# A change to a kernel

A Trainium2 kernel in raw Bass. Each change is traced through the code before it is run; then its result is given, and at the end why.

## The inputs

From the reference program:

~~~python
D_MODEL = 2048
BATCH = 1
SEQ = 256
DEPTH = 1
DEC_BATCH = 8
DEC_SEQ = 4
PAST_LEN = 2048
PAGE_SIZE = 128
CONV_WIDTH = D_MODEL // 2
CONV_K = 3
POOL_WIDTH = D_MODEL // 2
POOL_WINDOWS = (2, 4, 8, 16)
N_POOL_GROUPS = 4
POOL_GROUP = POOL_WIDTH // N_POOL_GROUPS
POOL_STATE = 15
CHUNK = 128
GMLP_WIDTH = D_MODEL // 2
GMLP_HEAD = 128
GMLP_HEADS = GMLP_WIDTH // GMLP_HEAD
N_BRANCH = 3
IN_COLS = 3 * CONV_WIDTH + POOL_WIDTH + 2 * GMLP_WIDTH + N_BRANCH * D_MODEL
N_GROUPS_MOE = 4
EXP_PER_GROUP = 4
N_EXPERTS = N_GROUPS_MOE * EXP_PER_GROUP
TOP_K = 2
D_FF_EXPERT = D_MODEL // 4
EPS = 1e-6
kernel_name = 'hybrid_conv_pool_gmlp_hmoe_step'
_drawn_inputs = setup_inputs
def setup_inputs(seed: int = 0) -> dict:
    key = jax.random.key(seed)
    ks = jax.random.split(key, 32)
    f32 = jnp.float32
    def nrm(k, shape, scale=1.0):
        return jax.random.normal(k, shape, f32) * scale
    D = D_MODEL
    return {
        'x_prompt': nrm(ks[0], (BATCH, SEQ, D)),
        'x_sample': nrm(ks[1], (DEC_BATCH, DEC_SEQ, D)),
        'c_prompt': nrm(ks[2], (BATCH, D)),
        'c_sample': nrm(ks[3], (DEC_BATCH, D)),
        'state_conv': nrm(ks[4], (DEPTH, DEC_BATCH, CONV_K - 1, CONV_WIDTH)),
        'state_pool': nrm(ks[5], (DEPTH, DEC_BATCH, POOL_STATE, POOL_WIDTH)),
        'w_ada': nrm(ks[6], (DEPTH, D, 6 * D), 0.2 * D ** -0.5),
        'b_ada': nrm(ks[7], (DEPTH, 6 * D), 0.01),
        'g_norm1': 1.0 + nrm(ks[8], (DEPTH, D), 0.05),
        'w_in': nrm(ks[9], (DEPTH, D, IN_COLS), D ** -0.5),
        'conv_w': nrm(ks[10], (DEPTH, CONV_K, CONV_WIDTH), CONV_K ** -0.5),
        'pool_w': nrm(ks[11], (DEPTH, N_POOL_GROUPS, POOL_GROUP, POOL_GROUP), POOL_GROUP ** -0.5),
        'pool_scale': 1.0 + nrm(ks[12], (DEPTH, POOL_WIDTH), 0.1),
        'g_v': 1.0 + nrm(ks[13], (DEPTH, GMLP_WIDTH), 0.05),
        'w_s': nrm(ks[14], (DEPTH, GMLP_HEADS, CHUNK, CHUNK), CHUNK ** -0.5),
        'b_s': 1.0 + nrm(ks[15], (DEPTH, GMLP_HEADS, CHUNK), 0.1),
        'w_br': nrm(ks[16], (DEPTH, N_BRANCH, CONV_WIDTH, D), CONV_WIDTH ** -0.5),
        'w_o': nrm(ks[17], (DEPTH, D, D), D ** -0.5),
        'g_norm2': 1.0 + nrm(ks[18], (DEPTH, D), 0.05),
        'w_rg': nrm(ks[19], (DEPTH, D, N_GROUPS_MOE), D ** -0.5),
        'b_rg': nrm(ks[20], (DEPTH, N_GROUPS_MOE), 0.01),
        'w_re': nrm(ks[21], (DEPTH, D, N_EXPERTS), D ** -0.5),
        'b_re': nrm(ks[22], (DEPTH, N_EXPERTS), 0.01),
        'w_gate': nrm(ks[23], (DEPTH, N_EXPERTS, D, D_FF_EXPERT), D ** -0.5),
        'w_up': nrm(ks[24], (DEPTH, N_EXPERTS, D, D_FF_EXPERT), D ** -0.5),
        'w_down': nrm(ks[25], (DEPTH, N_EXPERTS, D_FF_EXPERT, D), D_FF_EXPERT ** -0.5),
        'g_final': 1.0 + nrm(ks[26], (D,), 0.05),
    }
def setup_inputs(seed=0):
    import zlib
    import numpy as np
    out = dict(_drawn_inputs(seed))
    spreads = {}
    factors = {'b_ada': 2.971,
     'pool_scale': 4.403,
     'b_s': 4.389,
     'g_norm2': 4.323,
     'b_rg': 8.0,
     'b_re': 8.0}
    for name, (base, spread) in spreads.items():
        noise = np.random.default_rng([zlib.crc32(name.encode()), seed]).standard_normal(out[name].shape)
        drawn = base * np.exp(spread * noise) if base else spread * noise
        out[name] = __import__('jax').numpy.asarray(drawn.astype(out[name].dtype))
    for name, factor in factors.items():
        out[name] = (out[name] * factor).astype(out[name].dtype)
    return out
~~~

## The kernel

This version passes the check below. Parts that the changes do not touch are left out, as marked.

~~~python
from contextlib import ExitStack
import concourse.bass as bass
from concourse import mybir
from concourse.bass import ds
F32 = mybir.dt.float32
F32R = mybir.dt.float32r
I32 = mybir.dt.int32
ALU = mybir.AluOpType
ACT = mybir.ActivationFunctionType
AX_X = mybir.AxisListType.X
P = 128
D = 2048
KT = D // P
TP = 256
NB, NL = 8, 4
# ... lines 16 to 18 left out
NSEQ = 1 + NB
W = D // 2
WT = W // P
NPAR = 4
PST = 15
HALF = 8
NSPL = 3
NE, EPG, NG = 16, 4, 4
NR = NG + NE
FF = D // 4
FT = FF // P
CAP = 64
# ... lines 31 to 35 left out
ADA1_BLOCKS = 8
ADA_CHUNKS = 4
MIX_TILES = 48
MIX_RING = 6
# ... lines 40 to 45 left out
C_BADA, C_G1, C_G2, C_GF, C_GV, C_PS, C_CW = 0, 96, 112, 128, 144, 152, 160
N_PAR = 184
SH1, SC1, GT1, SH2, SC2, GT2 = (KT * i for i in range(6))
class Tally:
# ... lines 50 to 56 left out
    def link(self, ins):
        ins.then_inc(self.sem, 1)
        self.after()
    def after(self):
        if self.at is None:
# ... lines 62 to 66 left out
def build(nc, x_in, c_in, conv_in, pool_in, par_in, inv_in, w_ada, w_mix, w_gt, w_br, w_o, pool_w, w_s, b_s,
          w_r, b_r, w_gate, w_up, w_down, y_out, conv_out, pool_out, v_out):
    ctx = ExitStack()
    with ctx:
# ... lines 71 to 88 left out
        o_h = o_s + 2 * NSPL * HALF * P * 4 + 2 * KB
# ... lines 90 to 98 left out
        merged, = region(o_m, o_s, ("merged", [P, KT, T], F32))
# ... lines 100 to 110 left out
        wh, wl = region(o_s, o_h, ("wh", [P, NSPL, HALF, P], F32R), ("wl", [P, NSPL, HALF, P], F32R))
        hh, hl = region(o_h, o_y, ("hh", [P, KT, T], F32R), ("hl", [P, KT, T], F32R))
        mh, ml = region(o_h, o_y, ("mh", [P, KT, T], F32R), ("ml", [P, KT, T], F32R))
        proj, = region(o_y, o_p, ("proj", [P, MIX_TILES, T], F32))
        ysp, = region(o_y, o_p, ("ysp", [P, MIX_TILES, T], F32R))
        xa, sq1 = region(o_y, o_p, ("xa", [P, KT, T], F32), ("sq1", [P, KT, T], F32))
# ... lines 117 to 123 left out
        xg, hid, sg = region(o_y + 2 * KT * T * 4, o_p, ("xg", [P, KT, EPG * CAP], F32), ("hid", [P, FT, CAP], F32),
                             ("sg", [P, FT, CAP], F32))
        sT = [sT0, sT1]
        lasting = (
# ... lines 128 to 134 stand in the diff
        o_q = o_p + sum((size(shape) + 31) // 32 * 32 for _, shape, _ in lasting)
        cT, part = region(o_q, o_end, ("cT", [P, KT, 32], F32), ("part", [P, 512], F32))
        o_q2 = o_q + 4 * KB
        a1, a2, v_var, v_rs, v_t = region(
            o_q2, o_end, ("a1", [P, KT, NSEQ], F32), ("a2", [P, KT, NSEQ], F32), ("v_var", [P, T], F32),
# ... lines 140 to 143 left out
        oh, gc, tlo_b = region(o_q, o_end, ("oh", [P, 3, EPG * CAP], F32R), ("gc", [P, 3, EPG, CAP], F32),
# ... lines 145 to 150 left out
        bank = [ctx.enter_context(nc.psum_tensor(f"bank{k}", [P, 512], F32)) for k in range(8)]
# ... lines 152 to 168 left out
        gath_done, tr_done, st_done, scat_done, moe_used = (
            sem(n) for n in ("gath_done", "tr_done", "st_done", "scat_done", "moe_used"))
        sq_ready, std_ready, part_ready, hh_ready, hi_ready = (
            sem(n) for n in ("sq_ready", "std_ready", "part_ready", "hh_ready", "hi_ready"))
        hp_ready = sem("hp_ready")
        tile_saved = sem("tile_saved")
        yb_ready, vtok_a, sig_ready, mh_ready, thi_ready, exp_ready, lgp_ready = (
            sem(n) for n in ("yb_ready", "vtok_a", "sig_ready", "mh_ready", "thi_ready", "exp_ready", "lgp_ready"))
        xg_a, gu_saved, sg_ready, st_ready, ye_a = (
            sem(n) for n in ("xg_a", "gu_saved", "sg_ready", "st_ready", "ye_a"))
        dch, var_ready, mod_ready, h_ready, hl_ready, lo_ready, rs_ready = (
            sem(n) for n in ("dch", "var_ready", "mod_ready", "h_ready", "hl_ready", "lo_ready", "rs_ready"))
        vn_ready, vtok_d, yc_ready, merged_ready, ml_ready, x1_ready, tlo_ready = (
            sem(n) for n in ("vn_ready", "vtok_d", "yc_ready", "merged_ready", "ml_ready", "x1_ready", "tlo_ready"))
        exp_in, mk_ready, rounds_ready, oh_ready, gc_ready, xg_d, hid_ready, ye_d, acc_ready, round_ready, y_ready = (
            sem(n) for n in ("exp_in", "mk_ready", "rounds_ready", "oh_ready", "gc_ready", "xg_d", "hid_ready",
# ... lines 185 to 188 left out
        def mix_unit(it, k):
            if k >= 2 * MIX_RING:
                it, k = it + 1, k - 2 * MIX_RING
            s, h = k // 2, k % 2
            return (mixw[s][:, HALF * h:HALF * (h + 1), :], mix_loaded[s], it * 16 + 16, it * (2 * MIX_RING) + k, k % NSPL)
        def gate_unit(ot, k):
# ... lines 195 to 197 left out
            if k < 6:
                return (mixw[k // 2][:, HALF * (k % 2):HALF * (k % 2 + 1), :], mix_loaded[k // 2],
                        ot * 16 + 16 * (MIX_IT + 1), u, k % NSPL)
            return brw[:, HALF * (k - 6):HALF * (k - 5), :], br_loaded, ot * 16 + 16, u, k % NSPL
        def wo_unit(v, k):
            if k >= 6:
                v, k = v + 1, k - 6
            s, h = k // 2, k % 2
            return (mixw[s][:, HALF * h:HALF * (h + 1), :], mix_loaded[s], v * 16 + 16 * (MIX_IT + KT + 1),
                    v * 6 + (WO_BASE + k), k % NSPL)
        def mix_then_gates(it, k):
            return mix_unit(it, k) if it < MIX_IT - 1 or k < 2 * MIX_RING else gate_unit(0, k - 2 * MIX_RING)
        def gates_then_wo(ot, k):
            return gate_unit(ot, k) if ot < KT - 1 or k < GATE_HALVES else wo_unit(0, k - GATE_HALVES)
        from_one = {"tensor": (ada_sel, tr_done, gath_done, st_done), "scalar": (part_ready, st_ready, ye_a), "vector": (mod_ready, merged_ready, hid_ready, acc_ready, ye_d)}
        def slot_uses(k):
            return 16 * (ADA1_BLOCKS // 2) if k < 8 else 0
        block = ctx.enter_context(nc.Block())
        @block.sync
        def _(sp):
            sp.dma_start(xa[:], x_in).then_inc(x_loaded, 16)
            sp.dma_start(cT[:], c_in).then_inc(c_loaded, 16)
            sp.dma_start(par[:], par_in).then_inc(par_loaded, 16)
# ... lines 221 to 224 left out
            for k in range(8):
                sp.dma_start(ring8[k][:], ada_src(slice(KT * P * (k // 4), KT * P * (k // 4) + 512), k % 4))\
                    .then_inc(slot_loaded[k], 16)
            with sp.Fori(0, 3) as it:
                for k in range(8):
                    sp.wait_ge(ada_used, it * 8 + (k + 1))
                    sp.dma_start(ring8[k][:], ada_src(ds(it * 512 + (512 + KT * P * (k // 4)), 512), k % 4))\
# ... lines 232 to 247 left out
            with sp.Fori(1, MIX_IT) as it:
                for k in range(MIX_RING):
                    sp.wait_ge(lo_ready, it * 12 + (2 * k + 2 - 12))
                    sp.dma_start(mixw[k][:], w_mix[ds(it * MIX_RING + k, 1)].rearrange("a p k c -> p (a k) c"))\
                        .then_inc(mix_loaded[k], 16)
            def gate_load(ot, n, at_value):
                sp.wait_ge(lo_ready, at_value)
                sp.dma_start(mixw[n][:], w_gt[ds(ot * 3 + n, 1)].rearrange("a p k c -> p (a k) c"))\
                    .then_inc(mix_loaded[n], 16)
            def br_load(ot):
                sp.wait_ge(lo_ready, ot * GATE_HALVES + MIX_HALVES)
                sp.dma_start(brw[:], w_br[ds(ot, 1)].rearrange("a p k c -> p (a k) c")).then_inc(br_loaded, 16)
            def ada_load(ot, j):
                sp.wait_ge(ada_used, ot * 4 + (32 + j - 1))
                sp.dma_start(adaw[j % 2][:], ada_src(ds(ot * 512 + ADA1_BLOCKS * 512, 512), j))\
# ... lines 263 to 269 left out
            with sp.Fori(0, KT - 1) as ot:
# ... lines 271 to 279 left out
            def wo_load(v, s):
                sp.wait_ge(lo_ready, v * 6 + (WO_BASE + 2 * s + 2 - 6))
                sp.dma_start(mixw[s][:], w_o[ds(v * 3 + s, 1)].rearrange("a p k c -> p (a k) c"))\
# ... lines 283 to 286 left out
            def expert_load(n, c):
                k = (c + 3) % 12
                e = ds(n, 1)
# ... lines 290 to 299 left out
            sp.wait_ge(merged_ready, KT + 1)
            sp.dma_start(x1[:], x_in).then_inc(x1_loaded, 16)
            sp.wait_ge(ml_ready, 4)
            for c in (3, 4):
                expert_load(0, c)
            with sp.Fori(1, 5) as v:
# ... lines 306 to 312 left out
            with sp.Fori(1, NE) as n:
# ... lines 314 to 317 left out
            rounds = sp.value_load(rnd[0:1, 0:1], min_val=1, max_val=-(-T // CAP))
            with sp.If(rounds > 1):
                with sp.Fori(1, rounds) as r:
                    with sp.Fori(0, NE) as n:
                        for c in range(12):
                            sp.wait_ge(moe_used, r * (12 * NE) + n * 12 + (c + 1 - 12))
# ... lines 324 to 334 left out
        def _(gp):
# ... lines 336 to 350 left out
            gp.iota(w4[:], [[-1, 4]], base=4, channel_multiplier=0, allow_small_or_imprecise_dtypes=True)
            gp.iota(iota[:], [[1, CAP]], base=0, channel_multiplier=0,
# ... lines 353 to 362 left out
            for f in range(WT):
                cg, hc, bg, p_t = (proj[:, 4 * f + k, :] for k in range(4))
                zs = zzs[:, f]
                cw = [par[:, C_CW + 3 * f + k:C_CW + 3 * f + k + 1] for k in range(3)]
# ... lines 367 to 381 left out
                gp.tensor_tensor(yl, bg, yh.bitcast(F32), ALU.subtract).then_inc(ya_ready, 1)
# ... lines 383 to 409 left out
                chain.link(gp.tensor_tensor(p_t[:, 0:TP], mean[:, 16:NPP], pp[:, 16:NPP], ALU.subtract))
                gp.tensor_tensor(p_s, mean_s[:, :, 16:20], ps_[:, :, 16:20], ALU.subtract).then_inc(d_ready, 1)
# ... lines 412 to 417 left out
            for f in range(WT):
# ... lines 419 to 422 left out
                gp.tensor_tensor(ysp[:, 4 * f + 2, :], proj[:, 4 * f + 2, :],
                                 ysp[:, 4 * f + 3, :].bitcast(F32), ALU.subtract).then_inc(ybs_ready, 1)
            gp.wait_ge(v_stored, 16)
            gp.wait_ge(vtr_done, 6)
            for f in range(WT):
# ... lines 428 to 430 left out
                gp.tensor_tensor(ysp[:, 5 * WT + f, :], proj[:, 5 * WT + f, :],
                                 ysp[:, 4 * WT + f, :].bitcast(F32), ALU.subtract).then_inc(ycs_ready, 1)
# ... lines 433 to 439 left out
            gp.wait_ge(ada_sel, ADA1_BLOCKS + KT + 1)
# ... lines 441 to 445 left out
            gp.tensor_tensor(hs, x1[:, :, TP:T], v_rs[:, TP:T].unsqueeze(1).broadcast_to([P, KT, TS]), ALU.mult)\
                .then_inc(hs_ready, 1)
            hs4 = hs.rearrange("p f (b l) -> p f b l", l=NL)
            for k, by in enumerate((a2[:], mod[:, SH2:SH2 + KT, :])):
                gp.wait_ge(hs_ready, k + 1)
                gp.tensor_tensor(hs4, hs4, by[:, :, 1:NSEQ].unsqueeze(3).broadcast_to([P, KT, NB, NL]),
                                 (ALU.mult, ALU.add)[k]).then_inc(hs_ready, 1)
            for u in range(1, 12, 2):
# ... lines 454 to 459 left out
                for f in (0, 256):
                    f0 = 512 * q + f
                    last = gp.tensor_tensor(rest_rows(t_, f0, 256), piece[:, f:f + 256],
                                            thi[0:n, t_, f0:f0 + 256].bitcast(F32), ALU.subtract)
# ... lines 464 to 474 left out
            for f in range(3, KT, 4):
                chain.link(gp.tensor_scalar(h2[:, f, :], x1[:, f, :], par[:, C_GF + f:C_GF + f + 1], 0.0, ALU.mult, ALU.add))
# ... lines 477 to 480 left out
        def _(act):
# ... lines 482 to 485 left out
            def split_hi(unit):
                src, loaded, value, u, b = unit
                act.wait_ge(loaded, value)
                act.wait_ge(w_used, u + 1)
                act.activation(wh[:, b], src, ACT.Copy).then_inc(hi_ready, 1)
# ... lines 491 to 493 left out
            def save_part(n):
                act.wait_ge(ada_used, n * 4 + 4)
                act.wait_ge(ada_sel, n + 1)
                act.activation(part[:], bank[6][:], ACT.Copy).then_inc(part_ready, 1)
            def modulate(x, a, shift, q, n):
                act.wait_ge(h_ready, n)
                for f in (4 * q, 4 * q + 2):
                    last = act.activation(x[:, f, 0:TP], x[:, f, 0:TP], ACT.Identity, scale=a[:, f, 0:1],
                                          bias=mod[:, shift + f, 0:1])
                last.then_inc(hp_ready, 1)
            act.wait_ge(x_loaded, 16)
# ... lines 505 to 513 stand in the diff
            for k in range(NSPL):
                split_hi(mix_unit(0, k))
            def mix_step(it, s, unit):
                split_hi(unit(it, 2 * s + 3))
                act.wait_ge(w_used, it * 12 + (2 * s + 2 + NSPL))
                act.activation(proj[:, ds(it * MIX_RING + s, 1), :].rearrange("p a t -> p (a t)"),
                               bank[s][:, 0:T], ACT.Copy).then_inc(tile_saved, 1)
                split_hi(unit(it, 2 * s + 4))
            with act.Fori(0, MIX_IT - 1) as it:
                for s in range(MIX_RING):
                    mix_step(it, s, mix_unit)
            def save_vtok(u):
# ... lines 526 to 528 left out
                act.activation(vtok[0:n, tt, 512 * half_:512 * half_ + 512], bank[6 + half_][0:n, :], ACT.Copy)\
                    .then_inc(vtok_a, 1)
            for s in range(MIX_RING):
                mix_step(MIX_IT - 1, s, mix_then_gates)
                if s == 0:
                    for f in range(WT):
                        act.wait_ge(pool_mm, f + 1)
                        act.activation(proj[:, 4 * f + 2, :], bank[6 + f % 2][:, 0:T], ACT.Copy,
                                       scale=par[:, C_PS + f:C_PS + f + 1]).then_inc(yb_ready, 1)
                    act.wait_ge(d_ready, WT)
                    for k in range(2):
                        act.wait_ge(pst_stored[k], 16 * WT // 2)
                    act.wait_ge(conv_stored, 16)
                    act.activation(vsq[:], proj[:, 4 * WT:5 * WT, :], ACT.Square).then_inc(sq_ready, 1)
                if s == 1:
# ... lines 544 to 549 stand in the diff
                    act.wait_ge(w_used, ot * GATE_HALVES + (MIX_HALVES + 2 * n + 2 + NSPL))
                    act.wait_ge(merged_ready, ot + 1)
                    act.activation(sig[:, n, :], bank[n][:, 0:T], ACT.Sigmoid).then_inc(sig_ready, 1)
                    split_hi(unit(ot, 2 * n + 4))
                save_part(ot + ADA1_BLOCKS)
                for k in (9, 10, 11):
                    split_hi(unit(ot, k))
# ... lines 557 to 565 stand in the diff
            for k in range(3, 8):
                split_hi(wo_unit(4, k))
            root(3)
            for f in range(KT):
                act.wait_ge(h_ready, 4 + f + 1)
                act.activation(h2[:, f, 0:TP], h2[:, f, 0:TP], ACT.Identity, bias=mod[:, SH2 + f, 0:1])\
                    .then_inc(hp_ready, 1)
            act.wait_ge(logit_sums, 1)
            act.activation(lgp[:], bank[1][:, 0:T], ACT.Copy).then_inc(lgp_ready, 1)
            def take(u):
# ... lines 576 to 579 left out
                if u % 2 == 0:
                    last = act.activation(thi[0:n, t_, 512 * q:512 * q + 512], b[0:n, :], ACT.Copy)
                else:
                    if u >= 5:
                        act.wait_ge(tlp_ready, u - 3)
                    last = act.activation(ye[0:n, 512 * (u // 2 % 2):512 * (u // 2 % 2) + 512], b[0:n, :], ACT.Copy)
# ... lines 586 to 592 left out
            def experts(i):
                for q in range(4):
                    act.wait_ge(gath_done, i * 8 + (2 * q + 1) + 1)
                    act.activation(xg[:, 4 * q:4 * q + 2, :],
                                   bank[4].rearrange("p (a n) -> p a n", a=2) if q % 2 == 0 else
                                   bank[6].rearrange("p (a n) -> p a n", a=2), ACT.Copy).then_inc(xg_a, 1)
                for e in range(EPG):
                    m1 = i * EPG + (e + 1)
                    act.wait_ge(moe_used, m1 * 12 - 4)
                    act.wait_ge(tr_done, i * EPG + e + 1)
                    act.activation(gus[:], bank[0][:], ACT.Copy).then_inc(gu_saved, 1)
                    act.wait_ge(st_done, m1 + 1)
                    act.activation(sT[e % 2][:], bank[0][:, 0:T], ACT.Copy).then_inc(st_ready, 1)
                    act.wait_ge(tr_done, m1 + 1)
                    act.wait_ge(hid_ready, i * EPG + e + 1)
                    act.activation(sg[:], bank[1].rearrange("p (f c) -> p f c", f=FT)[:, :, 0:CAP], ACT.Silu)\
                        .then_inc(sg_ready, 1)
                    act.wait_ge(moe_used, m1 * 12)
                    act.activation(ye[:, 0:512], bank[2][:], ACT.Copy).then_inc(ye_a, 1)
            act.wait_ge(rounds_ready, 1)
            rounds = act.value_load(rnd[0:1, 0:1], min_val=1, max_val=-(-T // CAP))
            with act.Fori(0, rounds) as r:
                with act.Fori(0, NG) as g:
                    experts(r * NG + g)
            for j in range(8):
                act.wait_ge(acc_ready, rounds * (8 * NE) + (j + 2))
# ... lines 619 to 622 left out
        def _(dve):
# ... lines 624 to 627 left out
            def tt(out, a, b, op):
                return dve.tensor_tensor(out, a, b, op)
            def split_lo(unit):
                src, _, _, u, b = unit
                dve.wait_ge(hi_ready, u + 1)
                tt(wl[:, b], src, wh[:, b].bitcast(F32), ALU.subtract).then_inc(lo_ready, 1)
# ... lines 634 to 643 left out
            def seqs(ap):
                return ap[:, 1:NSEQ].unsqueeze(2).broadcast_to([P, NB, NL])
            def save_mod(n, chunk):
                dve.wait_ge(ada_sel, n + 1 + 1)
# ... lines 648 to 657 stand in the diff
                    return ap[:, :, 1:NSEQ].unsqueeze(3).broadcast_to([P, 4, NB, NL])
                xs = x[:, sl, TP:T].rearrange("p f (b l) -> p f b l", l=NL)
                chain.link(tt(xs, xs, seqs4(a[:, sl, :]), ALU.mult))
                for f in (4 * q + 1, 4 * q + 3):
                    dve.tensor_scalar(x[:, f, 0:TP], x[:, f, 0:TP], a[:, f, 0:1], mod[:, shift + f, 0:1], ALU.mult, ALU.add)
                tt(xs, xs, seqs4(mod[:, shift + 4 * q:shift + 4 * q + 4, :]), ALU.add).then_inc(h_ready, 1)
            dve.wait_ge(sums_done, 1)
# ... lines 665 to 682 stand in the diff
                for k in range(3, 15):
                    split_lo(mix_unit(it, k))
            for s in range(MIX_RING):
                for k in (2 * s + 3, 2 * s + 4):
                    split_lo(mix_then_gates(MIX_IT - 1, k))
                if s == 1:
                    dve.wait_ge(sums_done, 2)
                    rsqrt(bank[7][:, 0:T], W, 2)
                    for f in range(WT):
                        v = proj[:, 4 * WT + f, :]
                        dve.scalar_tensor_tensor(v, v, par[:, C_GV + f:C_GV + f + 1], v_rs[:], ALU.mult, ALU.mult)\
# ... lines 694 to 699 left out
            for h in range(WT):
                dve.wait_ge(mix_mm, h + 1)
                b = bank[4 + h % 4]
                u = proj[:, 5 * WT + h, :]
                tt(b[:, 0:TP].rearrange("p (n t) -> p n t", n=2), b[:, 0:TP].rearrange("p (n t) -> p n t", n=2),
                   bs[:, h, :].unsqueeze(1).broadcast_to([P, 2, P]), ALU.add)
# ... lines 706 to 711 stand in the diff
                    split_lo(unit(ot, k))
                br0 = ot * GATE_HALVES + (MIX_HALVES + 6 + NSPL)
                dst = merged[:, ds(ot, 1), :].rearrange("p a t -> p (a t)")
                dve.wait_ge(sig_ready, ot * 3 + (3 + 3))
                dve.wait_ge(w_used, br0 + 1)
                tt(gt[:, 0, :], bank[3][:, 0:T], sig[:, 0, :], ALU.mult)
                split_lo(unit(ot, 10))
                dve.wait_ge(w_used, br0 + 2)
# ... lines 720 to 725 stand in the diff
                tt(dst, dst, gt[:, 0, :], ALU.add).then_inc(merged_ready, 1)
            with dve.Fori(0, KT - 1) as ot:
                chain.loop(ot, 3)
# ... lines 729 to 738 stand in the diff
                dst = x1[:, o1, :].rearrange("p a t -> p (a t)")
                dve.wait_ge(w_used, v * 6 + (WO_BASE + 2 * s + 2 + NSPL))
                dve.scalar_tensor_tensor(dst[:, 0:TP], bank[s][:, 0:TP], gate1[:, 0:1], dst[:, 0:TP], ALU.mult, ALU.add)
                dve.wait_ge(x1_ready, v * 3 + (s + 3))
# ... lines 743 to 745 left out
            with dve.Fori(0, 4) as v:
                chain.loop(v, 3)
                for s in range(3):
                    for k in (2 * s + 3, 2 * s + 4):
                        split_lo(wo_unit(v, k))
                    save_x1(v, s)
            chain.end(4)
            for s in range(3):
                for k in (2 * s + 3, 2 * s + 4)[:1 if s == 2 else 2]:
# ... lines 755 to 761 stand in the diff
            for f in range(KT):
                dve.scalar_tensor_tensor(h2[:, f, 0:TP], x1[:, f, 0:TP], a2[:, f, 0:1], v_rs[:, 0:TP], ALU.mult,
                                         ALU.mult).then_inc(h_ready, 1)
            def rest(u):
# ... lines 766 to 768 left out
                for f in (0, 256):
                    f0 = 512 * q + f
                    last = tt(rest_rows(t_, f0, 256), bank[2 + u % 6][0:n, f:f + 256],
                              thi[0:n, t_, f0:f0 + 256].bitcast(F32), ALU.subtract)
# ... lines 773 to 782 left out
            def wide(ap, n):
                return ap.broadcast_to([P, 3, n])
            def reduce(out, src, op):
                chain.link(dve.tensor_reduce(out, src, AX_X, op))
            def top_of(src, m, eq, one, w):
                reduce(col(m), src, ALU.max)
                chain.link(tt(col(eq, 4), src, wide(col(m), 4), ALU.is_equal))
                chain.link(tt(col(eq, 4), col(eq, 4), w4[:].unsqueeze(1).broadcast_to([P, 3, 4]), ALU.mult))
                reduce(col(w), col(eq, 4), ALU.max)
                chain.link(tt(col(one, 4), col(eq, 4), wide(col(w), 4), ALU.is_equal))
            G_MAX, EQ, OHG, FIRST, SEL, M1, OH1, M2, OH2 = 0, 1, 5, 9, 10, 14, 15, 19, 20
            top_of(lg[:, :, 0:4], G_MAX, EQ, OHG, FIRST)
            chain.link(tt(col(26, 4), lg[:, :, 0:4], wide(col(G_MAX), 4), ALU.subtract))
            by_group = mk[:].rearrange("p t (g j) -> p t g j", g=NG)
            def spread(dst, four):
                dve_ = dst.rearrange("p t (g j) -> p t g j", g=NG)
                return tt(dve_, col(OHG, 4).unsqueeze(3).broadcast_to([P, 3, NG, EPG]),
                          four.unsqueeze(2).broadcast_to([P, 3, NG, EPG]), ALU.mult)
            chain.link(tt(by_group, lg[:, :, 4:20].rearrange("p t (g j) -> p t g j", g=NG),
                          col(OHG, 4).unsqueeze(3).broadcast_to([P, 3, NG, EPG]), ALU.mult))
# ... lines 803 to 806 left out
            tt(col(30), col(M2), col(M1), ALU.subtract).then_inc(exp_in, 1)
# ... lines 808 to 817 left out
            chain.link(tt(col(OH1, 4), col(OH1, 4), col(OH2, 4), ALU.add))
            chain.link(tt(col(OHG, 4), col(OHG, 4), valid[:].unsqueeze(2).broadcast_to([P, 3, 4]), ALU.mult))
            spread(mk[:], col(OH1, 4)).then_inc(mk_ready, 1)
            chain.link(spread(cb[:], col(EQ, 4)))
# ... lines 822 to 830 stand in the diff
            chain.link(dve.tensor_reduce(sc[:, 0, 0:1], sc[:, 0, 8:8 + NE], AX_X, ALU.max))
            chain.link(tt(sc[:, 0, 1:6], sc[:, 0, 0:1].broadcast_to([P, 5]), sc[:, 0, 1:6], ALU.is_gt))
            chain.link(dve.tensor_reduce(sc[:, 0, 6:7], sc[:, 0, 1:6], AX_X, ALU.add))
            dve.tensor_copy(rnd[:, 0:1], sc[:, 0, 6:7]).then_inc(rounds_ready, 1)
            rest(8)
            rest(10)
            def save_scat(j, total):
                dve.wait_ge(scat_done, total + (j + 1))
                b = 4 + 2 * (j % 2)
                for h in range(2):
                    last = tt(smp(scaled[:, j % 2, h, :]), smp(bank[b + h][:, TP:T]), seqs(mod[:, GT2 + 8 * h + j, :]), ALU.mult)
                last.then_inc(dch, 1)
                for h in range(2):
                    f = 8 * h + j
                    dve.scalar_tensor_tensor(x1[:, f, 0:TP], bank[b + h][:, 0:TP], mod[:, GT2 + f, 0:1], x1[:, f, 0:TP],
                                             ALU.mult, ALU.add)
                chain.after()
                tt(x1[:].rearrange("p (h j) t -> p h j t", h=2)[:, :, j, TP:T],
                   x1[:].rearrange("p (h j) t -> p h j t", h=2)[:, :, j, TP:T], scaled[:, j % 2], ALU.add).then_inc(acc_ready, 1)
# ... lines 850 to 859 stand in the diff
                   cb[:, :, four].unsqueeze(3).broadcast_to([P, 3, EPG, CAP]), ALU.mult).then_inc(gc_ready, 1)
                for q in range(4):
                    dve.wait_ge(gath_done, i * 8 + (2 * q + 2) + 1)
                    dve.tensor_copy(xg[:, 4 * q + 2:4 * q + 4, :],
# ... lines 864 to 874 stand in the diff
            rounds = dve.value_load(rnd[0:1, 0:1], min_val=1, max_val=-(-T // CAP))
            with dve.Fori(0, rounds) as r:
                with dve.Fori(0, NG) as g:
                    experts(r * NG + g, g)
                dve.tensor_scalar(rk[:], rk[:], -float(CAP), None, ALU.add).then_inc(round_ready, 1)
                dve.wait_ge(round_ready, r + 1)
            chain.loop(rounds, 8 * EPG * NG)
            for j in range(8):
                save_scat(j, rounds * (8 * NE))
# ... lines 884 to 886 left out
            for q in range(4):
                for f in range(4 * q, 4 * q + 3):
                    last = dve.scalar_tensor_tensor(h2[:, f, :], x1[:, f, :], par[:, C_GF + f:C_GF + f + 1], v_rs[:],
# ... lines 890 to 892 left out
        def _(pe):
# ... lines 894 to 911 left out
            def ada_select(n):
                pe.wait_ge(part_ready, n + 1 + 1)
                pe.wait_ge(mod_ready, n + 1)
                for c in range(4):
                    last = mm(bank[7][:, NSEQ * c:NSEQ * c + NSEQ], part[:, P * c:P * c + P], sel[:, 0:NSEQ], start=True, stop=True)
# ... lines 917 to 920 left out
            with pe.Fori(0, ADA1_BLOCKS // 2) as it:
                for b in range(2):
                    n = it * 2 + b
                    pe.wait_ge(part_ready, n + 1)
                    for j in range(ADA_CHUNKS):
                        ada_chunk(ring8[4 * b + j], j, slot_loaded[4 * b + j], it * 16 + 16)
                    ada_select(n)
            def half(unit, b, hi, lo, first, start, stop):
                _, _, _, u, s = unit
                pe.wait_ge(lo_ready, u + 1)
                for k in range(HALF):
                    out = bank[b][:, 0:T]
                    mm(out, wh[:, s, k, :], hi[:, first + k, :], start=start and k == 0, stop=False)
                    mm(out, wh[:, s, k, :], lo[:, first + k, :], start=False, stop=False)
                    last = mm(out, wl[:, s, k, :], hi[:, first + k, :], start=False, stop=stop and k == HALF - 1)
                last.then_inc(w_used, 1)
            def tile(unit_of, it, k, b, hi, lo):
                half(unit_of(it, k), b, hi, lo, 0, True, False)
                half(unit_of(it, k + 1), b, hi, lo, HALF, False, True)
            def mix_tile(it, s):
                pe.wait_ge(tile_saved, it * MIX_RING + (s + 1))
                pe.wait_ge(hl_ready, 2)
                half(mix_unit(it, 2 * s), s, hh, hl, 0, True, False)
                pe.wait_ge(hl_ready, 4)
                half(mix_unit(it, 2 * s + 1), s, hh, hl, HALF, False, True)
            with pe.Fori(0, MIX_IT - 1) as it:
                for s in range(MIX_RING):
                    mix_tile(it, s)
# ... lines 949 to 989 left out
            def branch(ot, n):
                pe.wait_ge([ya_ready, ybs_ready, ycs_ready][n], [WT, 2 * WT, 2 * WT][n])
                first = ysp[:, 0:4 * WT, :].rearrange("p (f k) t -> p k f t", k=4)
                hi, lo = [(first[:, 0], first[:, 1]), (first[:, 3], first[:, 2]),
                          (ysp[:, 4 * WT:5 * WT, :], ysp[:, 5 * WT:6 * WT, :])][n]
                half(gate_unit(ot, 6 + n), 3 + n, hi, lo, 0, True, True)
            def gates_step(ot):
                for n in range(3):
                    pe.wait_ge(sig_ready, ot * 3 + (n + 1))
                    tile(gate_unit, ot, 2 * n, n, hh, hl)
                    if n == 0:
                        pe.wait_ge(part_ready, ot + ADA1_BLOCKS + 1)
# ... lines 1002 to 1005 left out
                pe.wait_ge(merged_ready, ot + 1)
                for n in range(3):
                    branch(ot, n)
                    if n == 1:
                        ada_select(ot + ADA1_BLOCKS)
# ... lines 1011 to 1021 stand in the diff
            mm(bank[0][:, 0:T], ones[:], sqs[:], start=True, stop=True).then_inc(sums_done, 1)
            def logits(q):
                for c in range(4):
# ... lines 1025 to 1050 left out
            marks = mk[:].rearrange("p t e -> p (t e)")
            mm(bank[1][:, 0:3 * NE], tri[:], marks, start=True, stop=False)
            mm(bank[1][:, NE:3 * NE].rearrange("p (t e) -> p t e", e=NE), ones[:],
               mk[:, 0:1, :].broadcast_to([P, 2, NE]), start=False, stop=False)
            mm(bank[1][:, 2 * NE:3 * NE], ones[:], mk[:, 1, :], start=False, stop=True)
            mm(bank[1][:, 64:64 + 3 * NE], ones[:], marks, start=True, stop=True).then_inc(rank_done, 1)
            def scatter(j, e_before, total):
                b = 4 + 2 * (j % 2)
                pe.wait_ge(acc_ready, total + max(j - 1, 0) + 1)
                for h in range(2):
                    rows = slice(64 * h, 64 * h + 64)
                    last = mm(bank[b + h][:, 0:T], ye[rows, P * j:P * j + P], sT[e_before % 2][rows, :], start=True,
                              stop=True, tile_position=(64 * h, 0))
                last.then_inc(scat_done, 1)
            def experts(i):
                pe.wait_ge(oh_ready, i + 1)
                pe.wait_ge(acc_ready, i * (8 * EPG) + 1)
                for dp in range(8):
                    b = [4, 5, 6, 7][dp % 4]
                    if dp >= 4:
                        pe.wait_ge(xg_d if dp % 2 else xg_a, i * 4 + (dp // 2 - 1))
                    for d in range(2):
                        f0 = P * (2 * dp + d)
                        for t_, (_, n) in enumerate(TT):
                            mm(bank[b][:, 256 * d:256 * d + 256], thi[0:n, t_, f0:f0 + P], oh[0:n, t_, :],
                               start=t_ == 0, stop=False)
# ... lines 1077 to 1084 stand in the diff
                    pe.wait_ge(st_ready, m + 1)
                    if e == 0:
                        pe.wait_ge(gc_ready, i + 1)
                    for c in range(4):
# ... lines 1089 to 1094 stand in the diff
                                   tile_position=(0, 0))
                            b = mm(bank[0][CAP:2 * CAP, :], xg[:, kt, slots], up[:, k, :], start=kt == 0,
# ... lines 1097 to 1107 stand in the diff
                            last = mm(bank[0][CAP * h:CAP * h + CAP, c0:c0 + n], gc[0:n, t_, e], ident[0:n, 0:n],
                                      start=True, stop=True, tile_position=(0, CAP * h))
                    last.then_inc(st_done, 1)
# ... lines 1111 to 1116 stand in the diff
                        pe.wait_ge(slot_loaded[k], m * 16 + (16 + slot_uses(k)))
                        for b in range(2):
                            for h in range(2):
                                last = mm(bank[2 + b][CAP * h:CAP * h + CAP, :], hid[:, c, :],
                                          dring[k][:, 1024 * h + 512 * b:1024 * h + 512 * b + 512], start=c == 0,
                                          stop=c == FT - 1, tile_position=(0, CAP * h))
# ... lines 1123 to 1127 left out
            rounds = pe.value_load(rnd[0:1, 0:1], min_val=1, max_val=-(-T // CAP))
            with pe.Fori(0, rounds) as r:
                with pe.Fori(0, NG) as g:
                    experts(r * NG + g)
            pe.wait_ge(ye_a, rounds * NE + 1)
            pe.wait_ge(ye_d, rounds * NE + 1)
            for j in range(8):
                scatter(j, NE - 1, rounds * (8 * NE))
            pe.wait_ge(sqs_ready, 2)
            mm(bank[0][:, 0:T], ones[:], sqs[:], start=True, stop=True).then_inc(sums_done, 1)
def kernel(x_prompt, x_sample, c_prompt, c_sample, state_conv, state_pool, w_ada, b_ada, g_norm1, w_in,
# ... lines 1139 to 1151 left out
    c = np.pad(np.concatenate([c_prompt, c_sample]).T, ((0, 0), (0, 32 - NSEQ)))
# ... lines 1153 to 1158 left out
    inv = np.broadcast_to(inv, (P, NPAR, 16))
# ... lines 1160 to 1185 left out
~~~

## The check

Each version is built for the chip and then run in the instruction-level simulator with its race detector on. The run must end, and the outputs must be finite and agree with the reference within bounds. A version can fail by a data race, a semaphore race, a deadlock, NaN or inf, wrong values, a read of memory that it has not written, or a refusal by the build. The simulator fills memory that was never written with NaN and refuses most reads of bytes that still belong to an earlier tile.

## Change 1, to the kernel above

~~~diff
--- before.py
+++ after.py
@@ -128,7 +128,7 @@
             ("wr", [P, KT, 32], F32), ("mod", [P, 6 * KT, NSEQ], F32), ("par", [P, N_PAR], F32), ("ident", [P, P], F32),
             ("ones", [P, P], F32), ("tri", [P, P], F32), ("iota", [P, CAP], F32), ("sel", [P, NR], F32),
             ("w4", [P, 4], F32), ("br", [P, NR], F32), ("valid", [P, 3], F32), ("lg", [P, 3, NR], F32),
-            ("mk", [P, 3, NE], F32), ("cb", [P, 3, NE], F32), ("rk", [P, 3, NE], F32),
+            ("mk", [P, 3, NE], F32), ("cb", [P, 3, NE], F32), ("rk", [P, 3, NE + EPG], F32),
             ("sc", [P, 3, 40], F32), ("rnd", [P, 8], I32))
         wr, mod, par, ident, ones, tri, iota, sel, w4, br, valid, lg, mk, cb, rk, sc, rnd = region(o_p, o_end, *lasting)
         scaled, = region(o_p, o_p + size([P, KT, 32]), ("scaled", [P, 2, 2, TS], F32))
@@ -505,9 +505,9 @@
             for q in range(4):
                 act.activation(sq1[:, 4 * q:4 * q + 4, :], xa[:, 4 * q:4 * q + 4, :], ACT.Square).then_inc(sq_ready, 1)
             root(1)
-            with act.Fori(0, ADA1_BLOCKS) as n:
-                save_part(n)
             for q in range(4):
+                save_part(2 * q)
+                save_part(2 * q + 1)
                 modulate(xa, a1, SH1, q, q + 1)
                 act.wait_ge(hp_ready, q + 1)
                 act.activation(hh[:, 4 * q:4 * q + 4, :], xa[:, 4 * q:4 * q + 4, :], ACT.Copy).then_inc(hh_ready, 1)
@@ -544,6 +544,9 @@
                     root(2)
                 if s >= 3:
                     save_vtok(2 * (s - 3))
+            def merged_heads(q):
+                act.wait_ge(merged_ready, 4 * q + 4 + 1)
+                act.activation(mh[:, 4 * q:4 * q + 4, :], merged[:, 4 * q:4 * q + 4, :], ACT.Copy).then_inc(mh_ready, 1)
             def gates_step(ot, unit):
                 for n in range(3):
                     split_hi(unit(ot, 2 * n + 3))
@@ -557,9 +560,9 @@
             with act.Fori(0, KT - 1) as ot:
                 gates_step(ot, gate_unit)
             gates_step(KT - 1, gates_then_wo)
-            for q in range(4):
-                act.wait_ge(merged_ready, KT + 1)
-                act.activation(mh[:, 4 * q:4 * q + 4, :], merged[:, 4 * q:4 * q + 4, :], ACT.Copy).then_inc(mh_ready, 1)
+            for q in range(3):
+                merged_heads(q)
+            merged_heads(3)
             with act.Fori(0, 4) as v:
                 for k in range(3, 9):
                     split_hi(wo_unit(v, k))
@@ -648,10 +651,10 @@
                 bias = par[:, ds(chunk, 4)].unsqueeze(2).broadcast_to([P, 4, NSEQ])
                 tt(mod[:, ds(chunk, 4), :], bank[7][:, 0:4 * NSEQ].rearrange("p (c s) -> p c s", s=NSEQ), bias, ALU.add)\
                     .then_inc(mod_ready, 1)
-            def scales(a, first, g):
-                chain.link(dve.scalar_tensor_tensor(a[:], mod[:, first:first + KT, :], 1.0,
-                                                    par[:, g:g + KT].unsqueeze(2).broadcast_to([P, KT, NSEQ]),
-                                                    ALU.add, ALU.mult))
+            def scales(a, first, g, k0, n):
+                chain.link(dve.scalar_tensor_tensor(
+                    a[:, k0:k0 + n, :], mod[:, first + k0:first + k0 + n, :], 1.0,
+                    par[:, g + k0:g + k0 + n].unsqueeze(2).broadcast_to([P, n, NSEQ]), ALU.add, ALU.mult))
             def modulate(x, a, shift, q):
                 sl = slice(4 * q, 4 * q + 4)
                 def seqs4(ap):
@@ -665,18 +668,15 @@
             rsqrt(bank[0][:, 0:T], D, 1)
             chain.link(tt(xa[:], xa[:], v_rs[:].unsqueeze(1).broadcast_to([P, KT, T]), ALU.mult))
             dve.wait_ge(par_loaded, 48)
-            with dve.Fori(0, ADA1_BLOCKS // 2) as it:
-                save_mod(it * 2, it * 4)
-                save_mod(it * 2 + 1, it * 4 + KT)
-            dve.wait_ge(mod_ready, ADA1_BLOCKS + 1)
-            scales(a1, SC1, C_G1)
-            for q in range(5):
-                if q < 4:
-                    modulate(xa, a1, SH1, q)
-                if q >= 1:
-                    dve.wait_ge(hh_ready, q)
-                    sl = slice(4 * q - 4, 4 * q)
-                    tt(hl[:, sl, :], xa[:, sl, :], hh[:, sl, :].bitcast(F32), ALU.subtract).then_inc(hl_ready, 1)
+            for q in range(4):
+                save_mod(2 * q, SH1 + 4 * q)
+                save_mod(2 * q + 1, SC1 + 4 * q)
+                dve.wait_ge(mod_ready, 2 * q + 3)
+                scales(a1, SC1, C_G1, 4 * q, 4)
+                modulate(xa, a1, SH1, q)
+                dve.wait_ge(hh_ready, q + 1)
+                sl = slice(4 * q, 4 * q + 4)
+                tt(hl[:, sl, :], xa[:, sl, :], hh[:, sl, :].bitcast(F32), ALU.subtract).then_inc(hl_ready, 1)
             for k in range(NSPL):
                 split_lo(mix_unit(0, k))
             with dve.Fori(0, MIX_IT - 1) as it:
@@ -706,6 +706,10 @@
                 chain.link(tt(smp(b[:, TP:T]), smp(b[:, TP:T]), bs[:, h, 0:NL].unsqueeze(1).broadcast_to([P, NB, NL]),
                               ALU.add))
                 tt(u, b[:, 0:T], u, ALU.mult).then_inc(yc_ready, 1)
+            def merged_rests(q):
+                dve.wait_ge(mh_ready, q + 1)
+                sl = slice(4 * q, 4 * q + 4)
+                tt(ml[:, sl, :], merged[:, sl, :], mh[:, sl, :].bitcast(F32), ALU.subtract).then_inc(ml_ready, 1)
             def gates_step(ot, unit):
                 split_lo(unit(ot, 3))
                 for k in range(4, 10):
@@ -720,6 +724,9 @@
                 chain.link(tt(gt[:, 1, :], bank[4][:, 0:T], sig[:, 1, :], ALU.mult))
                 chain.link(tt(dst, gt[:, 0, :], gt[:, 1, :], ALU.add))
                 split_lo(unit(ot, 11))
+                if unit is gates_then_wo:
+                    for q in range(3):
+                        merged_rests(q)
                 save_mod(ot + ADA1_BLOCKS, ot * 4 + 2 * KT)
                 dve.wait_ge(w_used, br0 + 3)
                 chain.link(tt(gt[:, 0, :], bank[5][:, 0:T], sig[:, 2, :], ALU.mult))
@@ -729,10 +736,7 @@
                 gates_step(ot, gate_unit)
             chain.end(KT - 1)
             gates_step(KT - 1, gates_then_wo)
-            for q in range(4):
-                dve.wait_ge(mh_ready, q + 1)
-                sl = slice(4 * q, 4 * q + 4)
-                tt(ml[:, sl, :], merged[:, sl, :], mh[:, sl, :].bitcast(F32), ALU.subtract).then_inc(ml_ready, 1)
+            merged_rests(3)
             def save_x1(v, s):
                 o1 = ds(v * 3 + s, 1)
                 gate1 = mod[:, ds(v * 3 + (GT1 + s), 1), :].rearrange("p a s -> p (a s)")
@@ -755,7 +759,7 @@
                     split_lo(wo_unit(4, k))
                 save_x1(4, s)
             save_x1(5, 0)
-            scales(a2, SC2, C_G2)
+            scales(a2, SC2, C_G2, 0, KT)
             dve.wait_ge(sums_done, 3)
             rsqrt(bank[0][:, 0:T], D, 3)
             dve.sem_inc(rs_ready, 1)
@@ -822,9 +826,15 @@
             rest(4)
             rest(6)
             dve.wait_ge(rank_done, 1)
-            chain.link(dve.scalar_tensor_tensor(rk[:], bank[1][:, 0:3 * NE].rearrange("p (t e) -> p t e", e=NE), 1.0,
-                                                mk[:], ALU.add, ALU.mult))
-            chain.link(dve.tensor_scalar(rk[:], rk[:], -1.0, None, ALU.add))
+            chain.link(dve.scalar_tensor_tensor(rk[:, :, 0:NE], bank[1][:, 0:3 * NE].rearrange("p (t e) -> p t e", e=NE),
+                                                1.0, mk[:], ALU.add, ALU.mult))
+            chain.link(dve.tensor_scalar(rk[:, :, 0:NE], rk[:, :, 0:NE], -1.0, None, ALU.add))
+            dve.tensor_scalar(rk[:, :, NE:NE + EPG], rk[:, :, 0:EPG], -float(CAP), None, ALU.add)
+            def one_hot(four):
+                tt(oh[:].rearrange("p t (e c) -> p t e c", e=EPG),
+                   iota[:].unsqueeze(1).unsqueeze(1).broadcast_to([P, 3, EPG, CAP]),
+                   rk[:, :, four].unsqueeze(3).broadcast_to([P, 3, EPG, CAP]), ALU.is_equal).then_inc(oh_ready, 1)
+            one_hot(slice(0, EPG))
             chain.link(dve.tensor_reduce(sc[:, 0, 8:8 + NE], bank[1][:, 64:64 + 3 * NE].rearrange(
                 "p (t e) -> p e t", e=NE), AX_X, ALU.add))
             dve.tensor_scalar(sc[:, 0, 1:6], iota[:, 0:5], float(CAP), None, ALU.mult)
@@ -850,10 +860,6 @@
             def experts(i, g):
                 chain.loop(i, 8 * EPG)
                 four = ds(g * EPG, EPG)
-                dve.wait_ge(gath_done, i * 8 + 1)
-                tt(oh[:].rearrange("p t (e c) -> p t e c", e=EPG),
-                   iota[:].unsqueeze(1).unsqueeze(1).broadcast_to([P, 3, EPG, CAP]),
-                   rk[:, :, four].unsqueeze(3).broadcast_to([P, 3, EPG, CAP]), ALU.is_equal).then_inc(oh_ready, 1)
                 dve.wait_ge(oh_ready, i + 1)
                 dve.wait_ge(st_done, i * EPG + 1)
                 tt(gc[:], oh[:].bitcast(F32).rearrange("p t (e c) -> p t e c", e=EPG),
@@ -864,11 +870,16 @@
                                     bank[5 if q % 2 == 0 else 7].rearrange("p (a n) -> p a n", a=2)).then_inc(xg_d, 1)
                 for e in range(EPG):
                     m1 = i * EPG + (e + 1)
-                    for j in range(8):
+                    for j in range(6):
                         save_scat(j, i * (8 * EPG) + 8 * e)
+                    if e == EPG - 1:
+                        dve.wait_ge(gc_ready, i + 1)
+                        one_hot(ds(g * EPG + EPG, EPG))
                     dve.wait_ge(sg_ready, m1)
                     tt(hid[:], sg[:], bank[1].rearrange("p (f c) -> p f c", f=FT)[:, :, CAP:2 * CAP], ALU.mult)\
                         .then_inc(hid_ready, 1)
+                    for j in (6, 7):
+                        save_scat(j, i * (8 * EPG) + 8 * e)
                     dve.wait_ge(moe_used, m1 * 12)
                     dve.tensor_copy(ye[:, 512:1024], bank[3][:]).then_inc(ye_d, 1)
             dve.wait_ge(rounds_ready, 1)
@@ -1011,11 +1022,13 @@
             pe.wait_ge(yc_ready, WT)
             with pe.Fori(0, KT) as ot:
                 gates_step(ot)
-            pe.wait_ge(ml_ready, 4)
             with pe.Fori(0, 5) as v:
                 for s in range(3):
                     pe.wait_ge(x1_ready, v * 3 + (s + 1))
-                    tile(wo_unit, v, 2 * s, s, mh, ml)
+                    pe.wait_ge(ml_ready, 2)
+                    half(wo_unit(v, 2 * s), s, mh, ml, 0, True, False)
+                    pe.wait_ge(ml_ready, 4)
+                    half(wo_unit(v, 2 * s + 1), s, mh, ml, HALF, False, True)
             pe.wait_ge(x1_ready, 16)
             tile(wo_unit, 5, 0, 0, mh, ml)
             pe.wait_ge(sqs_ready, 1)
@@ -1077,8 +1090,6 @@
                             last = mm(bank[b][:, 256 * d:256 * d + 256], rest_rows(t_, f0, P), oh[0:n, t_, :],
                                       start=False, stop=t_ == 2)
                     last.then_inc(gath_done, 1)
-                pe.wait_ge(xg_a, i * 4 + 4)
-                pe.wait_ge(xg_d, i * 4 + 4)
                 for e in range(EPG):
                     m = i * EPG + e
                     slots = slice(CAP * e, CAP * e + CAP)
@@ -1089,6 +1100,9 @@
                         pe.wait_ge(slot_loaded[(2 * c + 3) % 12], m * 16 + (16 + slot_uses((2 * c + 3) % 12)))
                         pe.wait_ge(slot_loaded[(2 * c + 4) % 12], m * 16 + (16 + slot_uses((2 * c + 4) % 12)))
                         gate, up = ring8[(2 * c + 3) % 12], ring8[(2 * c + 4) % 12]
+                        if e == 0:
+                            pe.wait_ge(xg_a, i * 4 + (c + 1))
+                            pe.wait_ge(xg_d, i * 4 + (c + 1))
                         for k in range(4):
                             kt = 4 * c + k
                             a = mm(bank[0][0:CAP, :], xg[:, kt, slots], gate[:, k, :], start=kt == 0, stop=kt == KT - 1,
@@ -1097,11 +1111,16 @@
                                    stop=kt == KT - 1, tile_position=(0, CAP))
                         a.then_inc(moe_used, 1)
                         b.then_inc(moe_used, 1)
-                        if c == 0:
+                        if c == 1:
+                            if e == 0:
+                                pe.wait_ge(xg_a, i * 4 + 4)
+                                pe.wait_ge(xg_d, i * 4 + 4)
                             pe.wait_ge(ye_a, m + 1)
                             pe.wait_ge(ye_d, m + 1)
-                        for j in (2 * c, 2 * c + 1):
-                            scatter(j, e + 1, m * 8)
+                        if c > 0:
+                            scatter(c - 1, e + 1, m * 8)
+                    for j in (3, 4, 5):
+                        scatter(j, e + 1, m * 8)
                     pe.wait_ge(gu_saved, m + 1)
                     for t_, (c0, n) in enumerate(TT):
                         for h in range(2):
@@ -1111,6 +1130,8 @@
                     for f in range(FT):
                         last = mm(bank[1][:, P * f:P * f + P], gus[:, P * f:P * f + P], ident[:], start=True, stop=True)
                     last.then_inc(tr_done, 1)
+                    for j in (6, 7):
+                        scatter(j, e + 1, m * 8)
                     pe.wait_ge(hid_ready, m + 1 + 1)
                     for c in range(FT):
                         k = (c + 11) % 12
~~~

### Trace

1. Hunks in order.
 - `rk` grows from 16 to 20 columns.
 - ACT: the `save_part` loop is interleaved with `modulate`/`hh` (bank 6, `part`, `part_ready`).
 - ACT: `merged_heads(q)` waits for `merged_ready` 4q+5.
 - DVE: `scales` works on slices, and `save_mod`, `scales`, `modulate`, `hl` run per quarter.
 - DVE: `merged_rests(0..2)` moves inside the last gates step.
 - DVE: `one_hot` is issued once before the loop, then one group ahead, and the `gath_done` wait goes.
 - DVE: `save_scat` 6 and 7 follow `hid`.
 - PE: `ml_ready` is waited in halves, `xg_a`/`xg_d` per chunk, and scatters are spread out, with 6 and 7 after the transposes.

2. Space and bounds. `rk` goes from 192 to 240 bytes, padded to 256, so `o_q` moves 64 bytes. The growth is small and the total is not printed. The largest slice is `ds(g * EPG + EPG, EPG)` at g=3, columns 16..19, inside 20.

3. Can the ada pipeline stall? `mod_ready`, `ada_sel` and `part_ready` start at one. For q=0 ACT saves parts 0 and 1. PE's `ada_select(0)` needs part_ready 2 and mod_ready 1; select(1) needs 3 and 2. DVE's save_mod(0) and (1) wait for ada_sel 2 and 3, then wait mod_ready 3 = 1+2. It scales four tiles, modulates, raises h_ready to 1 and waits hh_ready 1. ACT waits h_ready 1, raises hp_ready and hh_ready. It then saves part 2 with ada_used 12 and ada_sel 3, both reachable. A middle trip, q=2, waits mod_ready 7 = 1+6. The last, q=3, waits 9. No cycle appears.

4. Chunks: the old loop wrote `it * 4` and `it * 4 + KT`; the new calls write SH1+4q and SC1+4q, with SH1=0 and SC1=16. `scales` reads 16+4q..16+4q+3, just written, and `modulate` reads 4q..4q+3. `a1` begins at o_q+4 KB, while `part` ends there, so early `a1` writes do not touch a live `part`.

5. Does an early `hh`/`hl` write hit ada weights still streaming into `ring8`? `hh` starts at `o_h`. The placement of `ring8` is left out. Experts 0's chunks 3 and 4 use slots 6 and 7 while `mixw` is live, so the slots seem to run from the `mixw` area upward. Eight slots of 8 KB end at 64 KB, and `mixw` (48 KB) plus `merged` (18 KB) would already pass that before `o_s`. This is consistent with no overlap but stays an inference.

6. `mh` aliases `hh`. `merged_heads(0)` waits only for merged_ready 5. But ACT is past gates_step(15), whose n=2 sigmoid waited for w_used through gate half 5, the last reader of `hh` and `hl`. Overwriting is ordered. The data, tiles 0..3, needs 1+4=5, which matches; q=3 needs 17.

7. Deadlock in the last gates step? DVE splits unit 11, then waits mh_ready 1..3. ACT reaches `merged_heads` after `split_hi` 11, which needs unit 8, branch 2, consumed. Branch 2 follows `ada_select(23)`, which waits part_ready 25 (ACT's save_part(23), earlier) and mod_ready 24 (1 plus saves 0..22). DVE's save_mod(23) is not needed there. It then saves, completes tile 15, and heads 3 proceeds.

8. PE's wo halves: half 0 reads mh/ml tiles 0..7, covered by `ml_ready` 2; half 1 by 4. Bank 0's sigmoid reader is earlier on ACT than `mh`, so `ml_ready` 2 orders it. Banks 1 and 2 come after 4.

9. `one_hot` values. Columns 16..19 hold columns 0..3 minus CAP. Group 3 of round r therefore forms round r+1's group 0. The round end subtracts CAP from all 20, preserving the relation, and `round_ready` is waited. The new column write finishes long before group 3 reads it, with chain waits between. `iota` is read unguarded two links later in the old code too, by the `sc` comparison, with only chain waits between, so its ordering already held by then.

10. `oh` reuse: at e=3 DVE has passed gath_done i*8+8+1 (q=3), so PE's reads have ended; `gc_ready` i+1 ends DVE's own read. The counts are oh_ready 1 before the loop and i+2 after group i. PE's gather i+1 still waits acc_ready 32(i+1)+1, so banks 4..7 are saved.

11. The first group's signal is earlier: `one_hot(slice(0, EPG))` precedes `rest(8)` and `rest(10)`, which read banks 4 and 6 and write rows that the gather multiplies. Formerly `oh_ready` came after both. Which wait holds PE now? `rounds_ready` is also raised before `rest(8)`. A wait before the rank matmuls cannot cover them, since DVE waits `rank_done` first. The remaining place is lines 1123 to 1127, left out before `pe.value_load`. GpSimd's odd rests also need a PE-side or DVE-side wait somewhere, and no printed line shows it. Five lines hold the down increment, a rounds wait, and room for waits on `tlo_ready` and `tlp_ready`. The point stays open, neither closed nor shown to fail.

12. Early `oh` bytes: 3072 from o_q, over `cT` and half of `part`, both finished with the ada phase. Other aliases in lines 145 to 150 are not seen.

13. `xg` per chunk: chunk c reads tiles 4c..4c+3, written by ACT and DVE at q=c, count i*4+c+1. Before scatter(0) at c=1 all four are waited, so banks 4..7 are drained. `ye_a` and `ye_d` move to c=1, still before the first read of `ye`, and before the down matmuls into banks 2 and 3. Bank 0 is held by `st_ready` m+1.

14. Scatter order per expert is 0,1,2 at c=1..3, then 3,4,5, then 6,7 after `tr_done`. Scatter 5 needs saves 0..3; 6 needs 0..4; 7 needs 0..5. DVE saves 0..5 before `sg_ready`, and sg needs only tr_done, ahead of scatter 6. DVE then raises `hid_ready` and saves 6 and 7, while PE's `hid_ready` wait follows scatter 7, so no cycle. Scatter 6 and 7 read `sT[(e+1) % 2]` while ACT writes `sT[e % 2]`. `ye` is rewritten only after moe_used m1*12, behind scatter 7 in PE order; the Trainium skill's TensorE page says matmuls complete in program order. The chain still counts 8 per expert.

15. Weighing: every count and alias in print closes. The riskiest new access is the first gather against `rest(8)`/`rest(10)` on bank 4 and bank 6, with its deciding waits unprinted; if absent, a data race comes first. The oh reuse is closed by the `gath_done` wait for q=3. The forecast leans towards a pass.

Verdict before the run: it passes the check (chance of passing: 68 in 100).

### Result

The version passed the check.

## Why change 1 passed

A near version failed with a data race:

~~~text
PsumBankConflict: PSUM bank conflict (core 0): PE WRITE(bank4) and the earlier Activation READ(bank4) both use PSUM bank 4, partitions 0-31, and nothing orders them: the earlier instruction is Activation instruction #460 and engine PE is only synchronized with Activation instructions through #459.
Prior Instruction I-1992 : ACT Activation wait:S[gath_done]>=R[Activation_tmp_1989] out=[dt.float32@xg_118_set+2048:[[4096, 128], [1, 512]]] in=[dt.float32@bank4_set:[[512, 128], [1, 512]], 0, 1, 0] func=ActivationFunctionType.Copy  update:S[xg_a]++1
[cut]
~~~

From that version to this one:

~~~diff
--- before.py
+++ after.py
@@ -1113,4 +1113,7 @@
                         b.then_inc(moe_used, 1)
                         if c == 1:
+                            if e == 0:
+                                pe.wait_ge(xg_a, i * 4 + 4)
+                                pe.wait_ge(xg_d, i * 4 + 4)
                             pe.wait_ge(ye_a, m + 1)
                             pe.wait_ge(ye_d, m + 1)
~~~

The place most easily broken is bank 4 in the first expert of a group. The block `pe.wait_ge(xg_a, i * 4 + 4)` / `pe.wait_ge(xg_d, i * 4 + 4)` no longer stands before the expert loop. Per chunk, PE waits only for `i * 4 + (c + 1)`, which is `i * 4 + 2` at c=1, so it knows only of q=0 and q=1.

ACT's q=2 copy reads bank 4 again. `scatter(0, ...)`, issued at c=1, writes banks 4 and 5. The two full waits under `if c == 1: if e == 0:` cover all four copies first. `ye_a`, `ye_d` at `m + 1` and `acc_ready` do not: at e=0 they cover the previous expert.

The near version lacks exactly these two waits. Its message names an `xg_118_set+2048` write: 2048 = 8 tiles × 256, so q=2, reading bank 4, with PE synchronized only through the instruction before it, likely q=1. The message gives only "PE WRITE(bank4)"; `scatter(0, ...)` is the likely writer.

The deciding rule comes from the message and the PSUM page: two engines on one bank and quadrant need an order. The former kernel had it from the removed block. The passing run shows nothing about a chip; not run there.

The trace in hindsight. The forecast was right. Step 13 decided it: "all four are waited, so banks 4..7 are drained". Step 15 still ranked another access as riskiest.

Step 9 is false in "two links later": between the new `one_hot` and the `sc` read of `iota` stands one `chain.link`, the `tensor_reduce`. Step 14's "sg needs only tr_done" is also not exact: ACT waits for `hid_ready` at `i * EPG + e + 1` as well, which the initial count and the previous experts already meet, so its conclusion stands.

Step 5 rested on an inferred `ring8` placement, step 11 on unprinted waits before `pe.value_load`, step 12 on unseen aliases. The pass settles these for the simulator: no race or wrong value was reported for the first gather against `rest(8)` and `rest(10)`. Which line orders them remains unprinted.

To carry over. When a full wait before a loop is split into per-chunk counts, check each other writer of the same PSUM banks that is issued between the chunks. It may need the full count earlier than the chunk's own operands do.
